# A change to a kernel

A Trainium2 kernel in Tile for eight cores. Each change is traced through the code before it is run; then its result is given, and at the end why.

## The inputs

From the reference program:

~~~python
D_MODEL = 1024
BATCH = 1
SEQ = 1024
DEPTH = 1
N_META = 16
CHUNK = 128
PAD = CHUNK - N_META
HEAD_DIM = 64
SB_HEADS = 4
SB_W = SB_HEADS * HEAD_DIM
SSD_HEADS = 8
SSD_W = SSD_HEADS * HEAD_DIM
SSD_GROUPS = 2
SSD_STATE = 128
SSD_CONV = 4
SSD_CONV_DIM = SSD_W + 2 * SSD_GROUPS * SSD_STATE
HG_HEADS = 4
HG_DK = 64
HG_DV = 64
HG_W = HG_HEADS * HG_DV
D_MIX = SB_W + SSD_W + HG_W
D_FF = 4 * D_MODEL
EPS = 1e-6
TINY = 1e-30
IN_SIZES = (SB_W, SB_W, SB_W,
            SSD_W, SSD_W, SSD_GROUPS * SSD_STATE, SSD_GROUPS * SSD_STATE, SSD_HEADS,
            HG_HEADS * HG_DK, HG_HEADS * HG_DK, HG_W, HG_W)
D_IN = 3 * SB_W + 2 * SSD_W + 2 * SSD_GROUPS * SSD_STATE + SSD_HEADS + 2 * HG_HEADS * HG_DK + 2 * HG_W
kernel_name = 'hymba_sb_ssd_hgrn2_block'
_first_inputs = setup_float32
_narrow_inputs = setup_float32
~~~

The reference program's inputs, by name, type and shape, before any split over the cores:

~~~text
x: bfloat16 [1, 1024, 1024]
meta_tokens: bfloat16 [16, 1024]
hg_lb_logits: bfloat16 [1, 256]
norm_mix_w: bfloat16 [1, 1024]
w_in: bfloat16 [1, 1024, 3336]
sb_q_norm: bfloat16 [1, 64]
sb_k_norm: bfloat16 [1, 64]
sb_out_norm: bfloat16 [1, 4, 64]
ssd_conv_w: bfloat16 [1, 4, 1024]
ssd_conv_b: bfloat16 [1, 1024]
ssd_dt_bias: bfloat16 [1, 8]
ssd_A_log: bfloat16 [1, 8]
ssd_D: bfloat16 [1, 8]
ssd_norm_w: bfloat16 [1, 2, 256]
hg_out_norm: bfloat16 [1, 4, 64]
w_out: bfloat16 [1, 1024, 1024]
norm_mlp_w: bfloat16 [1, 1024]
w_up: bfloat16 [1, 1024, 4096]
w_down: bfloat16 [1, 4096, 1024]
~~~

## The kernel

This version passes the check below. Parts that the changes do not touch are left out, as marked.

~~~python
import ml_dtypes
import numpy as np
import concourse.bass as bass
from concourse import mybir
from concourse.replica_groups import get_cc_xor_peer_info
F32 = mybir.dt.float32
BF = mybir.dt.bfloat16
ACT = mybir.ActivationFunctionType
ALU = mybir.AluOpType
AX = mybir.AxisListType
GROUPS = [list(range(8))]
EPS = 1e-6
NEG = -1e30
NT = 147
OWN = 19
LOG_TINY = 69.07755278982137
NUP = 4
HG_LEVELS = [64, 32, 16, 8, 4, 2, 1]
LOG_EXP = "natural_log_exp_and_others"
EXP_TANH = "exp_and_others"
def input_shard_spec():
    return {}
def _head_table():
    i = np.arange(128)
    blk = (i[:, None] // 64 == i[None, :] // 64) / 64.0
    return np.concatenate([np.eye(128), blk, np.full((128, 128), 1.0 / 1024)], axis=1)
def _bf16_table():
    i = np.arange(128)
    later = (i[:, None] > i[None, :]).astype(np.float64)
    strict = np.where(i[:, None] < i[None, :], 0.0, NEG)
    neg = np.where(i[:, None] <= i[None, :], 0.0, NEG)
    hg = np.zeros((128, 6, 32))
    s = (i % 32)[:, None]
    t = np.arange(32)[None, :]
    for n, b in enumerate([16, 8, 4, 2, 1]):
        hg[:, n] = (s // (2 * b) == t // (2 * b)) & (s % (2 * b) < b) & (t % (2 * b) >= b)
    hg[:, 5] = s == t
    return dict(later=later, upto=1.0 - later, strict=strict, neg=neg, hg=hg.reshape(128, 192))
def _core_table():
    t = np.zeros((8, 32), np.float32)
    for c in range(8):
        for s in range(8):
            t[c, 2 + s] = 0.0 if s < c else NEG
            t[c, 10 + s] = 1.0 if s < c else 0.0
    return t
def _sel_table():
    t = np.zeros((8, 19, 19))
    for c in range(8):
        t[c] = np.eye(19)
        if c == 0:
            for j in range(3):
                t[0, 16 + j, 16 + j] = 0.0
                t[0, 13 + j, 16 + j] = 1.0
    return t.reshape(8 * 19, 19)
def kernel(tc, ins, outs):
    with tc.manual_schedule():
        _body(tc, ins, outs)
def _body(tc, ins, outs):
    nc = tc.nc
    out = outs[0]
    V, A, G, T, SY = nc.vector, nc.scalar, nc.gpsimd, nc.tensor, nc.sync
    with tc.sbuf_pool(name="sb", bufs=1) as sb, tc.psum_pool(name="ps", bufs=1) as pp:
        def maker(pool):
            def f(shape, dt, name):
                return pool.tile(shape, dt, name=name, tag=name)
            return f
        S = maker(sb)
        pe = tc.sbuf_pool(name="early", bufs=1)
        SE = maker(pe.__enter__())
        def P(shape, dt=F32):
            return pp.tile(shape, dt, name="bank", tag="bank", bufs=5)
        def X(shape, dt=F32):
            return pp.tile(shape, dt, name="aux", tag="aux", bufs=3)
        def dram(a, name):
            return nc.inline_tensor(a, name=name)
# ... lines 76 to 78 left out
        parts = _bf16_table()
        cat = np.concatenate(list(parts.values()), axis=1).astype(bfd)
        tab_d = dram(cat, "tab_bf")
        sel_d = dram(_sel_table().astype(bfd), "tab_sel")
# ... lines 83 to 85 left out
        reset[:, :, 0] = 0.0
        f32cat = np.concatenate([tri, np.ones((128, 128), np.float32), reset.reshape(128, 80)], axis=1)
        tf_d = dram(f32cat, "tab_f32")
        core_d = dram(_core_table(), "tab_core")
        x = ins["x"]
        w_in = ins["w_in"]
        hgbuf = S([128, 3072], F32, "hgbuf")
        wqkv = hgbuf[:].bitcast(BF).rearrange("p (k n) -> p k n", k=8)
        def load_qkv(c0, ks):
            for k in ks:
                SY.dma_start(out=wqkv[:, k : k + 4, c0 : c0 + 256], in_=w_in[0, k * 128 : (k + 4) * 128, c0 : c0 + 256].rearrange("(k p) n -> p k n", p=128))
        ht = S([128, 384], BF, "ht")
        A.dma_start(out=ht[:], in_=head_d[:, :])
        ident, blk, mean_ = ht[:, 0:128], ht[:, 128:256], ht[:, 256:384]
        A.preload_act_table_set(LOG_EXP)
        nw = SE([16, 128], BF, "nw")
        G.dma_start(out=nw[0:8, :], in_=ins["norm_mix_w"][0].rearrange("(t p) -> t p", p=128))
        G.dma_start(out=nw[8:16, :], in_=ins["norm_mlp_w"][0].rearrange("(t p) -> t p", p=128))
        x2 = SE([19, 1024], BF, "x2")
        G.dma_start(out=x2[0:16, :], in_=ins["meta_tokens"][:, :])
        small = SE([34, 128], BF, "small")
        G.dma_start(out=small[32:33, :].rearrange("o (a b) -> o a b", a=2), in_=ins["sb_q_norm"][:, :].unsqueeze(1).to_broadcast([1, 2, 64]))
        G.dma_start(out=small[33:34, :].rearrange("o (a b) -> o a b", a=2), in_=ins["sb_k_norm"][:, :].unsqueeze(1).to_broadcast([1, 2, 64]))
        G.dma_start(out=small[0:32, :], in_=ins["ssd_conv_w"][0].rearrange("j (t p) -> (j t) p", p=128))
        cb8 = SE([128, 128], BF, "cb8")
        V.memset(cb8[:], 0.0)
        G.dma_start(out=cb8[0:8, :], in_=ins["ssd_conv_b"][0].rearrange("(t p) -> t p", p=128))
        b8 = S([128, 24], BF, "b8")
        G.dma_start(out=b8[:, 0:8], in_=ins["ssd_dt_bias"][0:1, :].to_broadcast([128, 8]))
        G.dma_start(out=b8[:, 8:16], in_=ins["ssd_A_log"][0:1, :].to_broadcast([128, 8]))
        G.dma_start(out=b8[:, 16:24], in_=ins["ssd_D"][0:1, :].to_broadcast([128, 8]))
        pid = nc.sync.partition_id()
        xo = S([128, 1024], BF, "xo")
        SY.dma_start(out=xo[:], in_=x[0, bass.ds(pid * 128, 128), :])
        SY.dma_start(out=x2[16:19, :], in_=x[0, bass.ds((pid * 128 + 1021) % 1024, 3), :])
        sel = SE([19, 19], BF, "sel")
        SY.dma_start(out=sel[:], in_=sel_d[bass.ds(pid * 19, 19), :])
        load_qkv(256, [0, 4])
        load_qkv(0, [0, 4])
        load_qkv(512, [0, 4])
        cc = S([128, 32], F32, "cc")
        def load_w(t, c0, n, ks):
            for k in ks:
                SY.dma_start(out=t[:, k, :], in_=w_in[0, k * 128 : (k + 1) * 128, c0 : c0 + n])
        tf = S([128, f32cat.shape[1]], F32, "tf")
        tab = S([128, cat.shape[1]], BF, "tab")
        abuf = S([128, 8256], BF, "abuf")
        wd = abuf[:].rearrange("p (k n) -> p k n", k=8)
        load_w(wd, 2304, 1032, range(8))
        SY.dma_start(out=tf[:], in_=tf_d[:, :])
        SY.dma_start(out=tab[:], in_=tab_d[:, :])
        SY.dma_start(out=cc[:], in_=core_d[bass.ds(pid, 1), :].to_broadcast([128, 32]))
        triu, onesf = tf[:, 0:128], tf[:, 128:256]
        reset10 = tf[:, 256:336]
        wx = SE([128, 8, 1024], BF, "wx")
        pos = {}
        o = 0
        for k, v in parts.items():
            pos[k] = tab[:, o : o + v.shape[1]]
            o += v.shape[1]
        later, upto, strict, neg = (pos[k] for k in ("later", "upto", "strict", "neg"))
        hgm = pos["hg"].rearrange("p (a b) -> p a b", a=6)
        wz = SE([128, 8, 512], BF, "wz")
        nsb = S([128, 256], BF, "nsb")
        nssd = S([128, 512], BF, "nssd")
        nhg = S([128, 256], BF, "nhg")
        wo = S([128, 8, 1024], BF, "wo")
        def load_up(tile, g):
            for k in range(0, 8, 2):
                SY.dma_start(out=tile[:, k : k + 2, :], in_=ins["w_up"][0, k * 128 : (k + 2) * 128, g * 512 : (g + 1) * 512].rearrange("(k p) n -> p k n", p=128))
        wup = {}
        for g in range(NUP):
            wup[g] = S([128, 8, 512], BF, "wup%d" % g)
        def load_later():
            for k in range(0, 8, 2):
                SY.dma_start(out=wz[:, k : k + 2, :], in_=w_in[0, k * 128 : (k + 2) * 128, 768:1280].rearrange("(k p) n -> p k n", p=128))
            for k in range(8):
                SY.dma_start(out=wo[:, k, :], in_=ins["w_out"][0, k * 128 : (k + 1) * 128, :])
            for g in range(NUP):
                load_up(wup[g], g)
        eps = S([128, 1], F32, "eps")
        V.memset(eps[:], EPS)
        def rsqrt(dst, src, scale):
            A.activation(dst, src, ACT.Ln, bias=eps[0 : src.shape[0], :], scale=scale)
            A.activation(dst, dst, ACT.Exp, scale=-0.5)
        diag = SE([128, 8, 4, 128], BF, "diag")
        zt = diag[:, 0].rearrange("p a b -> p (a b)")
        V.memset(zt, 0.0)
        def warm(n):
            pz_ = P([128, 512])
            for _ in range(n):
                T.matmul(pz_[:], lhsT=zt[:, 0:128], rhs=zt, start=True, stop=True)
        warm(8)
        dtr = S([128, 16], F32, "dtr")
        V.memset(dtr[:], 0.0)
        u = SE([128, 8, 150], BF, "u")
        G.memset(u[:, :, 0:3], 0.0)
        mine2f = S([128, 8, 42], F32, "mine2")
        mine2 = mine2f[:].bitcast(BF)
        every2f = S([128, 9, 42], F32, "every2")
        every2 = every2f[:].bitcast(BF)
        mine3f = S([128, 8, 42], F32, "mine3")
        mine3 = mine3f[:].bitcast(BF)
        every3f = S([128, 8, 42], F32, "every3")
        every3 = every3f[:].bitcast(BF)
        land2 = S([128, 8, 256], BF, "land2")
        first = S([128, 8], F32, "first")
        mhalf = S([128, 4], F32, "mhalf")
        G.memset(mhalf[:], -0.5)
        G.memset(first[:], 0.0)
        G.memset(first[:, 0:1], 1.0)
        G.memset(every2f[:, 0, :], 0.0)
        spm = S([128, 512], BF, "spm")
        G.memset(spm[:], 0.0)
        rowsm = SE([128, 768], BF, "rowsm")
        G.memset(rowsm[:], 0.0)
        xwm = SE([128, 512], BF, "xwm")
        G.memset(xwm[:], 0.0)
        pt = P([128, 16], BF)
        T.transpose(pt[:], nw[:], ident[0:16, 0:16])
        nwc = S([128, 16], F32, "nwc")
        V.tensor_copy(out=nwc[:], in_=pt[:])
        pxo = [X([128, 4, 128], BF) for _ in range(2)]
        for k in range(8):
            T.transpose(pxo[k // 4][:, k % 4, :], xo[:, k * 128 : (k + 1) * 128], ident)
        pxm = X([128, 8, 19])
        for k in range(8):
            T.matmul(pxm[:, k, :], lhsT=x2[:, k * 128 : (k + 1) * 128], rhs=sel[:], start=True, stop=True, skip_group_check=True)
        warm(2)
        orow = S([128, 1024], BF, "orow")
        msr = S([128, 2], F32, "msr")
        V.memset(msr[:], 1.0)
        V.scalar_tensor_tensor(out=orow[:], in0=xo[:], scalar=1.0, in1=xo[:], op0=ALU.mult, op1=ALU.mult, accum_out=msr[:, 0:1])
        xh = SE([128, 8, NT], BF, "xh")
        xl = SE([128, 8, NT], BF, "xl")
        ym = SE([128, 8, 19], F32, "ym")
        V.tensor_tensor(out=ym[:], in0=pxm[:], in1=nwc[:, 0:8].unsqueeze(2).to_broadcast([128, 8, 19]), op=ALU.mult)
        V.scalar_tensor_tensor(out=orow[0:19, :], in0=x2[:], scalar=1.0, in1=x2[:], op0=ALU.mult, op1=ALU.mult, accum_out=msr[0:19, 1:2])
        A.activation(xh[:, 0, OWN:NT], pxo[0][:, 0, :], ACT.Copy, scale=nwc[:, 0:1])
        A.activation(xh[:, 1, OWN:NT], pxo[0][:, 1, :], ACT.Copy, scale=nwc[:, 1:2])
        A.activation(xh[:, :, 0:OWN], ym[:], ACT.Copy)
        for k in range(2, 8):
            A.activation(xh[:, k, OWN:NT], pxo[k // 4][:, k % 4, :], ACT.Copy, scale=nwc[:, k : k + 1])
        mrh = S([128, 2], BF, "mrh")
        mrl = S([128, 2], BF, "mrl")
        rsqrt(msr[:], msr[:], 1.0 / 1024)
        for k in range(8):
            V.scalar_tensor_tensor(out=xl[:, k, OWN:NT], in0=pxo[k // 4][:, k % 4, :], scalar=nwc[:, k : k + 1], in1=xh[:, k, OWN:NT], op0=ALU.mult, op1=ALU.subtract)
            if k == 0:
                V.tensor_tensor(out=xl[:, :, 0:OWN], in0=ym[:], in1=xh[:, :, 0:OWN], op=ALU.subtract)
            if k == 3:
                V.tensor_copy(out=mrh[:], in_=msr[:])
                V.tensor_tensor(out=mrl[:], in0=msr[:], in1=mrh[:], op=ALU.subtract)
        thf = SE([128, 8 * NT], F32, "th")
        th = thf[:].rearrange("p (a b) -> p a b", a=8)
        mine = S([128, 768], BF, "mine")
        mk = mine[:, 0:512].rearrange("p (a b c) -> p a b c", a=2, b=2)
        km = S([128, 2, 2, 16], BF, "km")
        qh = S([128, 2, 128], BF, "qh")
        ql = S([128, 2, 128], BF, "ql")
        rbc = SE([128, NT], F32, "rbc")
        rr = SE([128, 2, NT], F32, "rr")
        def proj_pass(ps, c0, lo_col, src, ts=(0, 1)):
            for t in ts:
                for k in range(8):
                    w = wqkv[:, k, c0 + t * 128 : c0 + (t + 1) * 128]
                    T.matmul(ps[:, t, :], lhsT=w, rhs=src[:, k, lo_col:NT], start=(k == 0 and t == 0 and src is xh), stop=(k == 7 and src is xl), skip_group_check=True)
        def scale_rows(ps, lo_col, name):
            n = NT - lo_col
            nrm = SE([128, 2, n], F32, "n" + name)
            V.tensor_tensor(out=nrm[:], in0=ps[:], in1=rbc[:, lo_col:NT].unsqueeze(1).to_broadcast([128, 2, n]), op=ALU.mult)
            sq = SE([128, 2, n], BF, "sq" + name)
            A.activation(sq[:], nrm[:], ACT.Square)
            return nrm, sq
        def head_rsqrt(sq, n):
            pss = P([128, 2, n])
            T.matmul(pss[:], lhsT=blk, rhs=sq[:], start=True, stop=True)
            r = rr[:, :, 0:n]
            rsqrt(r, pss[:], 1.0)
            return r
        pk = P([128, 2, NT])
# ... lines 267 to 276 left out
        V.tensor_copy(out=cols[:], in_=pt[:])
        proj_pass(pk, 256, 0, xl)
        xn = SE([128, 8, NT], BF, "xn")
        def norm_k(k):
            V.scalar_tensor_tensor(out=xn[:, k, OWN:NT], in0=pxo[k // 4][:, k % 4, :], scalar=nwc[:, k : k + 1], in1=rbc[:, OWN:NT], op0=ALU.mult, op1=ALU.mult)
# ... lines 282 to 288 left out
        V.tensor_tensor(out=xn[:, :, 0:OWN], in0=ym[:], in1=rbc[:, 0:OWN].unsqueeze(1).to_broadcast([128, 8, OWN]), op=ALU.mult)
        rk = head_rsqrt(sqk, NT)
        proj_pass(pqr, 0, OWN, xl)
        V.scalar_tensor_tensor(out=nk[:], in0=nk[:], scalar=cols[:, 33:34], in1=rk, op0=ALU.mult, op1=ALU.mult)
        V.tensor_copy(out=mk[:, :, 0, :], in_=nk[:, :, OWN:NT])
        V.tensor_tensor(out=mk[:, :, 1, :], in0=nk[:, :, OWN:NT], in1=mk[:, :, 0, :], op=ALU.subtract)
        def row_proj(ps, w, c0, n, own=True):
            lo_t, hi_t = (OWN, NT) if own else (0, 128)
            for k in range(8):
                T.matmul(ps, lhsT=xn[:, k, lo_t:hi_t], rhs=w[:, k, c0 : c0 + n], start=(k == 0), stop=(k == 7))
        def make_diag(eng, ts):
            for t in ts:
                for j in range(4):
                    eng.tensor_scalar(out=diag[:, t, j, :], in0=ident, scalar1=cols[:, j * 8 + t : j * 8 + t + 1], scalar2=0.5, op0=ALU.mult, op1=ALU.mult)
        every = S([128, 8, 768], BF, "every")
        with tc.collective(replica_groups=GROUPS, shared_outs=[every[:]], sems=2) as co:
# ... lines 305 to 310 left out
            co.remote_dma_broadcast_einops(every[:, :, 512:768], mine[:, 512:768], remote_sem=co.sems[1], repeat="R p f -> S p R f")
            G.dma_start(out=nsb[:], in_=ins["sb_out_norm"][:, :, :].rearrange("o a b -> o (a b)").to_broadcast([128, 256]))
            G.dma_start(out=nssd[:], in_=ins["ssd_norm_w"][:, :, :].rearrange("o a b -> o (a b)").to_broadcast([128, 512]))
            G.dma_start(out=nhg[:], in_=ins["hg_out_norm"][:, :, :].rearrange("o a b -> o (a b)").to_broadcast([128, 256]))
# ... lines 315 to 320 left out
        V.tensor_scalar(out=qwc[:], in0=cols[:, 32:33], scalar1=0.125, scalar2=None, op0=ALU.mult)
        V.tensor_copy(out=km[:, :, 0, :], in_=nk[:, :, 0:16])
        V.tensor_tensor(out=km[:, :, 1, :], in0=nk[:, :, 0:16], in1=km[:, :, 0, :], op=ALU.subtract)
        rq = head_rsqrt(sqq, 128)
        V.scalar_tensor_tensor(out=nq[:], in0=nq[:], scalar=qwc[:], in1=rq, op0=ALU.mult, op1=ALU.mult)
        V.tensor_copy(out=qh[:], in_=nq[:])
        V.tensor_tensor(out=ql[:], in0=nq[:], in1=qh[:], op=ALU.subtract)
# ... lines 328 to 330 left out
        A.activation(aneg[:], b8[:, 8:16], ACT.Exp)
        A.preload_act_table_set("softplus")
        vm = S([16, 256], BF, "vm")
        A.activation(vm[:], pvm[0:16, :], ACT.Copy)
        V.tensor_scalar(out=cb8[:], in0=cb8[:], scalar1=0.5, scalar2=None, op0=ALU.mult)
# ... lines 336 to 342 left out
        def d_step(k):
            st, sp_ = k == 0, k == 7
            for t in range(2):
                T.matmul(pf[:, t, :], lhsT=wd[:, k, 264 + t * 128 : 264 + (t + 1) * 128], rhs=xn[:, k, :], start=(st and t == 0), stop=sp_, skip_group_check=True)
            T.matmul(pdt[:, 0:8], lhsT=xn[:, k, OWN:NT], rhs=wd[:, k, 0:8], start=st, stop=sp_)
            T.matmul(pdm, lhsT=xn[:, k, 0:128], rhs=wd[:, k, 0:8], start=st, stop=sp_, skip_group_check=True)
            T.matmul(pim, lhsT=xn[:, k, 0:128], rhs=wd[:, k, 520:776], start=False, stop=sp_, skip_group_check=True)
            for t in range(2):
                T.matmul(pq[:, t, :], lhsT=wd[:, k, 8 + t * 128 : 8 + (t + 1) * 128], rhs=xn[:, k, OWN:NT], start=(st and t == 0), stop=sp_, skip_group_check=True)
            T.matmul(pig[:], lhsT=xn[:, k, OWN:NT], rhs=wd[:, k, 520:1032], start=st, stop=sp_)
        for k in range(4):
            d_step(k)
        sp = S([128, 8, 512], BF, "sp")
        def z_pair(slots, out_aps, biases, n, diag_mask=False):
# ... lines 357 to 361 left out
            for si, kap in enumerate(slots):
                for hp in range(2):
                    for khl, qt in ((0, qh), (1, qh), (0, ql)):
                        for par, z in ((0, za), (1, zb)):
                            r0, r1 = par * 64, par * 64 + 64
                            first = khl == 0 and qt is qh and not diag_mask
                            T.matmul(z[:, si, hp, :], lhsT=kap[r0:r1, hp, khl, :], rhs=qt[r0:r1, hp, :], start=first, stop=(qt is ql), skip_group_check=diag_mask)
            for si in range(len(slots)):
                for par, z in ((0, za), (1, zb)):
                    kw = {} if biases[si] is None else dict(bias=biases[si])
                    A.activation(out_aps[si][:, par * 256 : par * 256 + 256].rearrange("p (a b) -> p a b", a=2), z[:, si], ACT.Softplus, **kw)
        ek = every[:, :, 0:512].rearrange("p r (a b c) -> p r a b c", a=2, b=2)
        def z_slots(s0, s1):
            z_pair([ek[:, s] for s in range(s0, s1)], [sp[:, s, :] for s in range(s0, s1)], [cc[:, 2 + s : 3 + s] for s in range(s0, s1)], 128)
# ... lines 376 to 379 left out
        pi, pg = pig[:, 0:256], pig[:, 256:512]
        V.tensor_tensor(out=dtr[:, 0:8], in0=pdt[:, 0:8], in1=b8[:, 0:8], op=ALU.add)
        V.tensor_tensor(out=dtr[0:16, 8:16], in0=pdm[0:16, :], in1=b8[0:16, 0:8], op=ALU.add)
        dt2 = S([128, 16], F32, "dt2")
        nl = S([128, 2, NT], F32, "nl")
        A.activation(dt2[:], dtr[:], ACT.Softplus)
        A.activation(nl[:], pf[:], ACT.Softplus, scale=-1.0)
        graw = SE([128, 256], F32, "graw")
        V.tensor_copy(out=graw[:], in_=pg)
# ... lines 389 to 392 left out
        V.tensor_tensor(out=pa[:], in0=dt, in1=aneg[:], op=ALU.mult)
        pam = S([16, 8], F32, "pam")
        V.tensor_tensor(out=pam[:], in0=dtm, in1=aneg[0:16, :], op=ALU.mult)
        nah = S([128, 8], BF, "nah")
        V.tensor_scalar(out=nah[:], in0=pa[:], scalar1=-1.0, scalar2=None, op0=ALU.mult)
        nal = S([128, 8], BF, "nal")
        V.scalar_tensor_tensor(out=nal[:], in0=pa[:], scalar=-1.0, in1=nah[:], op0=ALU.mult, op1=ALU.subtract)
        vi = S([128, 256], BF, "vi")
        V.tensor_copy(out=vi[:], in_=pi)
        qraw = SE([128, 2, 128], F32, "qraw")
        V.tensor_copy(out=qraw[:], in_=pq[:])
        spf = S([128, 2, NT], F32, "spf")
        V.tensor_tensor(out=spf[:], in0=pf[:], in1=nl[:], op=ALU.add)
        kg = S([128, 2, NT], BF, "kg")
        G.tensor_scalar(out=nsb[:], in0=nsb[:], scalar1=-1.0, scalar2=None, op0=ALU.mult)
        G.tensor_scalar(out=nssd[:], in0=nssd[:], scalar1=0.5, scalar2=None, op0=ALU.mult)
        G.tensor_scalar(out=nhg[:], in0=nhg[:], scalar1=0.25, scalar2=None, op0=ALU.mult)
# ... lines 410 to 413 left out
        def decay_matrix(g):
            sgm = X([128, 4, 128])
            T.matmul(sgm[:], lhsT=ident, rhs=neg.unsqueeze(1).to_broadcast([128, 4, 128]), start=True, stop=False, skip_group_check=True)
            for j in range(4):
                h = g * 4 + j
                for n_ in (nah, nal):
                    T.matmul(sgm[:, j, :], lhsT=n_[:, h : h + 1].to_broadcast([128, 128]), rhs=upto, start=False, stop=(n_ is nal and j == 3), skip_group_check=True)
            return sgm
        def decay_exp(g):
            A.activation(dec[g][:], dec[g][:], ACT.Exp)
# ... lines 424 to 433 left out
        V.tensor_scalar(out=nl[:], in0=nl[:], scalar1=LOG_TINY, scalar2=None, op0=ALU.min)
        for t in range(2):
            V.tensor_tensor_scan(out=cn[:, t, :], data0=onesf, data1=nl[:, t, OWN:NT], initial=0.0, op0=ALU.mult, op1=ALU.add)
        cm = S([128, 2, 16], F32, "cm")
        for t in range(2):
            V.tensor_tensor_scan(out=cm[:, t, :], data0=onesf[:, 0:16], data1=nl[:, t, 0:16], initial=0.0, op0=ALU.mult, op1=ALU.add)
        acs = S([128, 16], F32, "acs")
        V.tensor_copy(out=acs[:], in_=pc[:, 0:16])
        acm = S([16, 16], F32, "acm")
        V.tensor_copy(out=acm[:], in_=pc[0:16, 16:32])
        wend = S([128, 8], F32, "wend")
        V.tensor_tensor(out=wend[:], in0=acs[:, 0:8], in1=acs[:, 8:16], op=ALU.subtract)
        wendm = S([16, 8], F32, "wendm")
        V.tensor_tensor(out=wendm[:], in0=acm[:, 0:8], in1=acm[:, 8:16], op=ALU.subtract)
        de = SE([128, 2, 144], F32, "de")
        V.tensor_tensor(out=de[:, :, 0:128], in0=cn[:, :, 127:128].to_broadcast([128, 2, 128]), in1=cn[:], op=ALU.subtract)
        V.tensor_tensor(out=de[:, :, 128:144], in0=cm[:, :, 15:16].to_broadcast([128, 2, 16]), in1=cm[:], op=ALU.subtract)
        G.memset(land2[:], 0.0)
        G.tensor_copy(out=mine2f[:, :, 40], in_=acs[:, 8:16])
        G.tensor_copy(out=mine2f[:, :, 41].rearrange("p (a q) -> p a q", a=2), in_=cn[:, :, 127:128].to_broadcast([128, 2, 4]))
        dl = hgbuf[:, 0:2048].rearrange("p (a b) -> p a b", a=8)
        el = hgbuf[:, 2048:3072].bitcast(BF).rearrange("p (a b) -> p a b", a=8)
        cnf = cn[:].rearrange("p a b -> p (a b)")
        for n, b in enumerate(HG_LEVELS):
# ... lines 458 to 463 left out
        V.tensor_copy(out=dl[:, 7, :], in_=cnf)
        for g, sgm in enumerate((sg0, sg1)):
            V.tensor_tensor(out=dec[g][:], in0=sgm[:], in1=acs[:, g * 4 : g * 4 + 4].unsqueeze(2).to_broadcast([128, 4, 128]), op=ALU.add)
        z_slots(4, 6)
        z_slots(6, 7)
        A.preload_act_table_set(EXP_TANH)
        ee = SE([128, 2, 144], BF, "ee")
        A.activation(ee[:], de[:], ACT.Exp, scale=-1.0)
        A.activation(kg[:], spf[:], ACT.Exp, scale=-1.0)
        A.activation(wend[:], wend[:], ACT.Exp)
        A.activation(wendm[:], wendm[:], ACT.Exp)
        A.activation(mine2f[:, :, 40:42], mine2f[:, :, 40:42], ACT.Exp, scale=-1.0)
        tq = SE([128, 2, 128], BF, "tq")[:]
        A.activation(tq, qraw[:], ACT.Tanh, scale=0.5)
        A.activation(el, dl, ACT.Exp, scale=-1.0)
        sg = S([128, 256], F32, "sg")
        A.activation(sg[:], graw[:], ACT.Tanh, scale=0.5)
        ea = S([128, 8], F32, "ea")
        A.activation(ea[:], acs[:, 0:8], ACT.Exp, scale=-1.0)
        ggs, ws = {}, {}
        order = [7, 6, 5, 4, 3, 2, 1, 0, 8]
        abf = abuf[:].bitcast(F32)
        def gexp(n):
            s = order[n]
            np_ = 16 if s == 8 else 128
            ggs[n] = abf[0:np_, (n % 4) * 512 : (n % 4 + 1) * 512]
            A.activation(ggs[n], spm[0:16, :] if s == 8 else sp[:, s, :], ACT.Exp, scale=-1.0)
        sz = S([128, 512], F32, "sz")
        groups = ((0, 3), (3, 6), (6, 8))
# ... lines 493 to 498 left out
        for (t0, t1), ps in zip(groups, pu):
            V.tensor_copy(out=u[:, t0:t1, 3:150], in_=ps[:])
        G.memset(hgbuf[:, 1024:1280], 0.0)
        G.tensor_scalar(out=sg[:], in0=sg[:], scalar1=1.0, scalar2=None, op0=ALU.add)
        G.tensor_tensor(out=sg[:], in0=sg[:], in1=graw[:], op=ALU.mult)
        G.tensor_tensor(out=sg[:], in0=sg[:], in1=nhg[:], op=ALU.mult)
        ke = SE([128, 2, 144], BF, "ke")
        V.tensor_tensor(out=ke[:, :, 0:128], in0=ee[:, :, 0:128], in1=kg[:, :, OWN:NT], op=ALU.mult)
        V.tensor_tensor(out=ke[:, :, 128:144], in0=ee[:, :, 128:144], in1=kg[:, :, 0:16], op=ALU.mult)
        xbc = S([128, 8, NT], BF, "xbc")
        def conv_mm(t0, t1):
            ps = P([128, t1 - t0, NT])
            for t in range(t0, t1):
                T.matmul(ps[:, t - t0, :], lhsT=cb8[:], rhs=ident[:, t : t + 1].to_broadcast([128, NT]), start=True, stop=False)
                for j in range(4):
                    T.matmul(ps[:, t - t0, :], lhsT=diag[:, t, j, :], rhs=u[:, t, j : j + NT], start=False, stop=(j == 3))
            return ps
        def conv_act(ps, t0, t1):
            A.activation(th[:, t0:t1, :], ps[:], ACT.Tanh)
        def conv_out(ps, t0, t1):
            V.scalar_tensor_tensor(out=xbc[:, t0:t1, :], in0=th[:, t0:t1, :], scalar=1.0, in1=ps[:], op0=ALU.add, op1=ALU.mult)
        qs = S([128, 2, 128], BF, "qs")
        V.scalar_tensor_tensor(out=qs[:], in0=tq, scalar=1.0, in1=qraw[:], op0=ALU.add, op1=ALU.mult)
        kq = abuf[:, 6144:7936].rearrange("p (a b) -> p a b", a=7)
        ko = abuf[:, 7936:8192]
        V.tensor_copy(out=ko.rearrange("p (a b) -> p a b", a=2), in_=kg[:, :, OWN:NT])
        qo = qs[:].rearrange("p a b -> p (a b)")
        def kq_level(n):
            b = HG_LEVELS[n]
            ev = el[:, n, :].rearrange("p (m c) -> p m c", c=2 * b)
            ov = kq[:, n, :].rearrange("p (m c) -> p m c", c=2 * b)
            kv = ko.rearrange("p (m c) -> p m c", c=2 * b)
            qv = qo.rearrange("p (m c) -> p m c", c=2 * b)
            V.tensor_tensor(out=ov[:, :, 0:b], in0=ev[:, :, 0:b], in1=kv[:, :, 0:b], op=ALU.mult)
            V.tensor_tensor(out=ov[:, :, b : 2 * b], in0=ev[:, :, b : 2 * b], in1=qv[:, :, b : 2 * b], op=ALU.mult)
# ... lines 534 to 557 left out
        def z_step(k):
            T.matmul(pz[:], lhsT=xn[:, k, OWN:NT], rhs=wz[:, k, :], start=(k == 0), stop=(k == 7))
# ... lines 560 to 565 left out
        V.tensor_copy(out=rows[:], in_=ptr[:].rearrange("p a b -> p (a b)"))
# ... lines 567 to 577 left out
        def hb(ap, n):
            return ap.unsqueeze(2).to_broadcast([n, 8, 64])
        def h3(ap):
            return ap.rearrange("p (h d) -> p h d", h=8)
        wdt = S([128, 8], F32, "wdt")
        V.tensor_tensor(out=wdt[:], in0=wend[:], in1=dt, op=ALU.mult)
        xwd = SE([128, 512], BF, "xwd")
        V.tensor_tensor(out=h3(xwd[:]), in0=h3(rows[:, 0:512]), in1=hb(wdt[:], 128), op=ALU.mult)
# ... lines 586 to 591 left out
        V.tensor_copy(out=mine2[:, :, 0:64], in_=pst[:].rearrange("p (h d) -> p h d", h=8))
# ... lines 593 to 597 left out
        decay_exp(1)
        A.activation(sz[:], pz[:], ACT.Tanh, scale=0.5)
        ptm = P([128, 6, 128], BF)
        for t in range(6):
            T.transpose(ptm[:, t, :], xbc[:, t, 0:128], ident)
        xdt = S([128, 512], BF, "xdt")
        G.tensor_tensor(out=h3(xdt[:]), in0=h3(rows[:, 0:512]), in1=hb(dt, 128), op=ALU.mult)
# ... lines 605 to 609 left out
        V.tensor_tensor(out=wendm[:], in0=wendm[:], in1=dtm, op=ALU.mult)
        for n in range(3):
            kq_level(n)
        V.scalar_tensor_tensor(out=sz[:], in0=sz[:], scalar=1.0, in1=pz[:], op0=ALU.add, op1=ALU.mult)
        ev_ = every[:, :, 512:768]
        suf = [X([128, 256]) for _ in range(2)]
        osb = X([128, 4, 64])
        eb = abuf[:, 4096:6144].rearrange("p (a b c) -> p a b c", a=2, b=4)
        def suffix(n):
            s = order[n]
            np_ = 16 if s == 8 else 128
            for par in range(2):
                c0 = par * 256
                src = spm[:, c0 : c0 + 256] if s == 8 else sp[:, s, c0 : c0 + 256]
                if n > 0:
                    T.matmul(suf[par][:], lhsT=upto, rhs=sp[:, order[n - 1], c0 : c0 + 256], start=False, stop=False, skip_group_check=True)
                T.matmul(suf[par][:], lhsT=later, rhs=src, start=(n == 0), stop=True, skip_group_check=True)
                j = (2 * n + par) % 4
                E_, w_ = eb[0:np_, 0, j, :], eb[0:np_, 1, j, :]
                A.activation(E_, suf[par][0:np_, :], ACT.Exp, scale=-1.0)
                ws[n, par] = w_
                V.scalar_tensor_tensor(out=w_, in0=ggs[n][:, c0 : c0 + 256], scalar=-1.0, in1=E_, op0=ALU.add, op1=ALU.mult)
        def attend(n):
            s = order[n]
            vsrc = vm[:] if s == 8 else (mine[:, 512:768] if s == 7 else ev_[:, s, :])
            for par in range(2):
                for hp in range(2):
                    h = hp * 2 + par
                    T.matmul(osb[:, h, :], lhsT=ws[n, par][:, hp * 128 : (hp + 1) * 128], rhs=vsrc[:, h * 64 : (h + 1) * 64], start=(n == 0 and h == 0), stop=(n == 8 and h == 3), skip_group_check=True)
        sc = hgbuf[:, 1024:1280].bitcast(BF).rearrange("p (a b) -> p a b", a=4)
        sd = hgbuf[:, 1920:2048].rearrange("p (a b) -> p a b", a=4)
        def hg_levels(par):
            r0, r1 = par * 64, par * 64 + 64
            pd = P([128, 2, 6, 32])
            for hp in range(2):
                for n in range(6):
                    for m in range(4):
                        c0 = hp * 128 + m * 32
                        lt = kq[r0:r1, n + 2, c0 : c0 + 32] if n < 5 else ko[r0:r1, c0 : c0 + 32]
                        rt = kq[r0:r1, n + 2, c0 : c0 + 32] if n < 5 else qo[r0:r1, c0 : c0 + 32]
                        T.matmul(pd[m * 32 : m * 32 + 32, hp, n, :], lhsT=lt, rhs=rt, start=True, stop=True, skip_group_check=True, tile_position=(r0, m * 32))
            po = P([128, 2, 128])
            for hp in range(2):
                c0 = hp * 128
                T.matmul(po[0:64, hp, 64:128], lhsT=kq[r0:r1, 0, c0 : c0 + 64], rhs=kq[r0:r1, 0, c0 + 64 : c0 + 128], start=True, stop=True, skip_group_check=True, tile_position=(r0, 0))
                for m in range(2):
                    c1 = c0 + m * 64
                    T.matmul(po[m * 64 : m * 64 + 32, hp, m * 64 + 32 : m * 64 + 64], lhsT=kq[r0:r1, 1, c1 : c1 + 32], rhs=kq[r0:r1, 1, c1 + 32 : c1 + 64], start=True, stop=True, skip_group_check=True, tile_position=(r0, m * 64))
            md = hgbuf[:, 1536:1920].rearrange("p (h n t) -> p h n t", h=2, n=6)
            for hp in range(2):
                V.tensor_tensor(out=md[:, hp], in0=pd[:, hp], in1=hgm, op=ALU.mult)
            A.activation(sc[0:64, par::2, 64:128], po[0:64, :, 64:128], ACT.Copy)
            for m in range(2):
                A.activation(sc[m * 64 : m * 64 + 32, par::2, m * 64 + 32 : m * 64 + 64], po[m * 64 : m * 64 + 32, :, m * 64 + 32 : m * 64 + 64], ACT.Copy)
            V.tensor_reduce(out=sd[:, par::2, :], in_=md.rearrange("p h n t -> p h t n"), op=ALU.add, axis=AX.X)
        Mt = hgbuf[:, 2048:2560].bitcast(BF).rearrange("p (a b) -> p a b", a=8)
        ydz = hgbuf[:, 0:512]
        sze = hgbuf[:, 512:1024]
        yt = hgbuf[:, 1024:1536]
        stm = S([128, 512], BF, "stm")
        def decay_cb(g):
            G.tensor_tensor(out=Mt[:, g * 4 : g * 4 + 4, :], in0=cb[:, g : g + 1, :].to_broadcast([128, 4, 128]), in1=dec[g][:], op=ALU.mult)
        def prefix():
            for run, c0, c1, w in ((run64, 0, 64, 40), (run16, 64, 80, 41)):
                for c in range(8):
                    st = every2[:, c, c0:c1]
                    if c < 2:
                        V.tensor_copy(out=run[:, c, :], in_=st)
                    else:
                        V.scalar_tensor_tensor(out=run[:, c, :], in0=run[:, c - 1, :], scalar=every2f[:, c, w : w + 1], in1=st, op0=ALU.mult, op1=ALU.add)
                V.tensor_copy(out=mine3[:, :, c0:c1], in_=run)
            for w in (40, 41):
                V.tensor_tensor_scan(out=mine3f[:, :, w], data0=every2f[:, 0:8, w], data1=first[:], initial=0.0, op0=ALU.mult, op1=ALU.add)
        def meta_state():
            psm = P([128, 512])
            for g in range(2):
                T.matmul(psm[:, g * 256 : (g + 1) * 256], lhsT=rowsm[:, 512 + g * 128 : 640 + g * 128], rhs=xwm[:, g * 256 : (g + 1) * 256], start=True, stop=True)
            A.activation(stm[:], psm[:], ACT.Copy)
        run64 = hgbuf[:, 2560:3072].rearrange("p (a b) -> p a b", a=8)
        run16 = hgbuf[:, 1280:1408].rearrange("p (a b) -> p a b", a=8)
        stmw = S([128, 512], BF, "stmw")
        hsmw = S([128, 2, 64], BF, "hsmw")
        with tc.collective(replica_groups=GROUPS, shared_outs=[every2f[:], every3f[:]], sems=2) as co:
            co.remote_dma_broadcast_einops(every2f[:, 1:9, :], mine2f[:], remote_sem=co.sems[0], rearrange="R p S f -> S p R f")
            suffix(0)
            A.activation(cb, pcb[:], ACT.Copy)
            gexp(1)
            decay_cb(0)
            hg_levels(0)
            A.activation(rowsm[0:16, :], ptm[0:16].rearrange("p a b -> p (a b)"), ACT.Copy)
            gexp(2)
            suffix(1)
            attend(0)
            co.wait_inc(co.sems[0], 16, acquire=[every2f[:, 1:9, :]])
            prefix()
            decay_cb(1)
            co.remote_dma_broadcast_einops(every3f[:], mine3f[:], remote_sem=co.sems[1], rearrange="R p S f -> S p R f")
            hg_levels(1)
            gexp(3)
            suffix(2)
            G.tensor_tensor(out=h3(xwm[0:16, :]), in0=h3(rowsm[0:16, 0:512]), in1=hb(wendm[:], 16), op=ALU.mult)
            attend(1)
            gexp(4)
            suffix(3)
            G.tensor_tensor(out=h3(xD[:]), in0=h3(rows[:, 0:512]), in1=hb(b8[:, 16:24], 128), op=ALU.mult)
            for m in range(4):
                G.tensor_copy(out=sc[m * 32 : m * 32 + 32, :, m * 32 : m * 32 + 32], in_=sd[m * 32 : m * 32 + 32])
            attend(2)
            meta_state()
            gexp(5)
            suffix(4)
            G.tensor_tensor(out=h3(sze), in0=h3(sz[:]), in1=hb(ea[:], 128), op=ALU.mult)
            co.wait_inc(co.sems[1], 16, acquire=[every3f[:]])
        pe.__exit__(None, None, None)
        pw = tc.sbuf_pool(name="wup", bufs=1, reuse_waits="tile")
        SW = maker(pw.__enter__())
        for g in range(NUP, 8):
            wup[g] = SW([128, 8, 512], BF, "wup%d" % g)
        pm = tc.sbuf_pool(name="mix", bufs=1, reuse_waits="tile")
        es_m = pm.__enter__()
        SM = maker(es_m)
        for g in range(NUP, 8):
            load_up(wup[g], g)
        G.tensor_tensor(out=h3(stmw[:]), in0=h3(stm[:]), in1=hb(every3f[:, :, 40], 128), op=ALU.mult)
        G.tensor_tensor(out=hsmw[:], in0=hsm[:], in1=every3f[:, 0::4, 41:42].to_broadcast([128, 2, 64]), op=ALU.mult)
        pyd = P([128, 512])
        T.matmul(pyd[:], lhsT=ident, rhs=xD[:], start=True, stop=False, skip_group_check=True)
        for h in range(8):
            T.matmul(pyd[:, h * 64 : (h + 1) * 64], lhsT=Mt[:, h, :], rhs=xdt[:, h * 64 : (h + 1) * 64], start=False, stop=(h == 7), skip_group_check=True)
        attend(3)
        gexp(6)
        suffix(5)
        V.tensor_tensor(out=ydz, in0=pyd[:], in1=sz[:], op=ALU.mult)
        ohg = P([128, 4, 64])
        for h in range(4):
            T.matmul(ohg[:, h, :], lhsT=sc[:, h, :], rhs=vi[:, h * 64 : (h + 1) * 64], start=(h == 0), stop=False, skip_group_check=True)
        attend(4)
        gexp(7)
        suffix(6)
        sss = SM([128, 2], F32, "sss")
        hss = SM([128, 8], F32, "hss")
        hsq = SM([128, 8, 64], F32, "hsq")
        pyo = [None, None]
        def rsqrt_small(ap):
            G.tensor_scalar(out=ap, in0=ap, scalar1=EPS, scalar2=None, op0=ALU.add)
            G.tensor_tensor(out=ap, in0=ap, in1=mhalf[:, 0 : ap.shape[1]], op=ALU.pow)
        def cross_mm(g):
            pyo[g] = P([128, 256])
            T.matmul(pyo[g][:], lhsT=xbc[:, 6 + g, OWN:NT], rhs=every3[:, 4 * g : 4 * g + 4, 0:64], start=True, stop=False)
            T.matmul(pyo[g][:], lhsT=xbc[:, 6 + g, OWN:NT], rhs=stmw[:, g * 256 : (g + 1) * 256], start=False, stop=True)
        def cross_v(g):
            c = slice(g * 256, (g + 1) * 256)
            V.tensor_tensor(out=yt[:, c], in0=pyo[g][:], in1=sze[:, c], op=ALU.mult)
            V.tensor_tensor(out=yt[:, c], in0=yt[:, c], in1=ydz[:, c], op=ALU.add)
        def cross_a(g):
            c = slice(g * 256, (g + 1) * 256)
            ysq = SM([128, 256], BF, "ysq%d" % g)
            A.activation(ysq[:], yt[:, c], ACT.Square, scale=1.0 / 32, accum_out=sss[:, g : g + 1])
        oT = hgbuf[:, 1536:2048].bitcast(BF).rearrange("p (a b) -> p a b", a=8)
        def o_transpose(k0, k1):
            pt = P([128, k1 - k0, 128], BF)
            for k in range(k0, k1):
                T.transpose(pt[:, k - k0, :], orow[:, k * 128 : (k + 1) * 128], ident)
            V.tensor_copy(out=oT[:, k0:k1, :], in_=pt[:])
        for h in range(4):
            for s in range(2):
                rhs = hsmw[:, h // 2, :] if s else every3[:, h // 2 * 4 : h // 2 * 4 + 4, 64:80]
                T.matmul(ohg[:, h, :], lhsT=qg[:, h // 2, h % 2, :], rhs=rhs, start=False, stop=(h == 3 and s == 1), skip_group_check=True)
        cross_mm(0)
        cross_mm(1)
        attend(5)
        gexp(8)
        suffix(7)
        cross_v(0)
        cross_v(1)
        cross_a(0)
        cross_a(1)
        attend(6)
        suffix(8)
        rsqrt_small(sss[:])
        A.activation(hsq[:, 0:4, :], ohg[:], ACT.Square, scale=1.0 / 16)
        V.tensor_reduce(out=hss[:, 0:4], in_=hsq[:, 0:4, :], op=ALU.add, axis=AX.X)
        rsqrt_small(hss[:, 0:4])
        for g in range(2):
            V.scalar_tensor_tensor(out=orow[:, 256 + g * 256 : 512 + g * 256], in0=yt[:, g * 256 : (g + 1) * 256], scalar=sss[:, g : g + 1], in1=nssd[:, g * 256 : (g + 1) * 256], op0=ALU.mult, op1=ALU.mult)
        attend(7)
        attend(8)
        o_transpose(2, 6)
        A.activation(hsq[:, 4:8, :], osb[:], ACT.Square, scale=0.125)
        V.tensor_reduce(out=hss[:, 4:8], in_=hsq[:, 4:8, :], op=ALU.add, axis=AX.X)
        rsqrt_small(hss[:, 4:8])
        for h in range(4):
            V.scalar_tensor_tensor(out=orow[:, 768 + h * 64 : 832 + h * 64], in0=ohg[:, h, :], scalar=hss[:, h : h + 1], in1=sg[:, h * 64 : (h + 1) * 64], op0=ALU.mult, op1=ALU.mult)
        for h in range(4):
            V.scalar_tensor_tensor(out=orow[:, h * 64 : (h + 1) * 64], in0=osb[:, h, :], scalar=hss[:, 4 + h : 5 + h], in1=nsb[:, h * 64 : (h + 1) * 64], op0=ALU.mult, op1=ALU.mult)
        pm.__exit__(None, None, None)
        pl = tc.sbuf_pool(name="late", bufs=1, reuse_waits="tile")
        es_l = pl.__enter__()
        SL = maker(es_l)
        hT = SL([128, 8, 128], BF, "hT")
        h_ = SL([128, 1024], F32, "h_")
        hhi = SL([128, 8, 128], BF, "hhi")
        hlo = SL([128, 8, 128], BF, "hlo")
        ss = SL([128, 1], F32, "ss2")
        uT = sp[:].rearrange("p a (b c) -> p (a b) c", c=128)
        rls = [hgbuf[:, 2048 + j * 512 : 2560 + j * 512] for j in range(2)]
        wdn = [abuf[:, j * 4096 : (j + 1) * 4096].rearrange("p (k n) -> p k n", k=8) for j in range(2)]
        wdn += [SL([128, 8, 512], BF, "wdn%d" % j) for j in range(2)]
        def load_down(tile, f0, c0):
            for f in range(0, 8, 2):
                SY.dma_start(out=tile[:, f : f + 2, :], in_=ins["w_down"][0, (f0 + f) * 128 : (f0 + f + 2) * 128, c0 : c0 + 512].rearrange("(k p) n -> p k n", p=128))
        for j in range(4):
            load_down(wdn[j], j * 8, 0)
        ph = [X([128, 4, 128]) for _ in range(2)]
        for d in range(8):
            T.matmul(ph[d // 4][:, d % 4, :], lhsT=xo[:, d * 128 : (d + 1) * 128], rhs=ident, start=(d % 4 == 0), stop=False, skip_group_check=True)
        def w_out(k0, k1, last):
            for d in range(8):
                for k in range(k0, k1):
                    T.matmul(ph[d // 4][:, d % 4, :], lhsT=wo[:, k, d * 128 : (d + 1) * 128], rhs=oT[:, k, :], start=False, stop=(last and k == k1 - 1), skip_group_check=True)
                if last and d % 4 == 3:
                    for e in range(d - 3, d + 1):
                        if d == 7:
                            A.activation(hT[:, e, :], ph[e // 4][:, e % 4, :], ACT.Copy, scale=nwc[:, 8 + e : 9 + e])
                        else:
                            V.tensor_scalar(out=hT[:, e, :], in0=ph[e // 4][:, e % 4, :], scalar1=nwc[:, 8 + e : 9 + e], scalar2=None, op0=ALU.mult)
        w_out(2, 6, False)
        o_transpose(6, 8)
        o_transpose(0, 2)
        w_out(6, 8, False)
        w_out(0, 2, True)
        def h_split():
            for c in range(2):
                A.activation(hhi[:, c * 4 : c * 4 + 4, :], ph[c][:], ACT.Copy)
                V.tensor_tensor(out=hlo[:, c * 4 : c * 4 + 4, :], in0=ph[c][:], in1=hhi[:, c * 4 : c * 4 + 4, :], op=ALU.subtract)
        def h_rows():
            for c in range(2):
                ps = P([128, 512])
                for d in range(4):
                    for src in (hhi, hlo):
                        T.matmul(ps[:, d * 128 : (d + 1) * 128], lhsT=src[:, c * 4 + d, :], rhs=ident, start=(src is hhi and d == 0), stop=(src is hlo), skip_group_check=True)
                V.tensor_copy(out=h_[:, c * 512 : (c + 1) * 512], in_=ps[:])
            A.activation(hlo[:].rearrange("p a b -> p (a b)"), h_[:], ACT.Square, accum_out=ss[:])
            V.tensor_scalar(out=ss[:], in0=ss[:], scalar1=1.0 / 1024, scalar2=EPS, op0=ALU.mult, op1=ALU.add)
            V.reciprocal(out=ss[:], in_=ss[:])
        def down(ps, f, c0, n):
            w = wdn[f // 8] if c0 == 0 else wup[f // 8]
            o0 = c0 % 512
            T.matmul(ps, lhsT=uT[:, f, :], rhs=w[:, f % 8, o0 : o0 + n], start=(f == 0), stop=(f == 31))
        for g in range(8):
            ps = P([128, 4, 128])
            for f, k in [(f, k) for f in range(4) for k in range(8)] if g else [(f, k) for k in range(8) for f in range(4)]:
                T.matmul(ps[:, f, :], lhsT=wup[g][:, k, f * 128 : (f + 1) * 128], rhs=hT[:, k, :], start=(k == 0 and (g > 0 or f == 0)), stop=(k == 7), skip_group_check=(g == 0))
            rl = rls[g % 2]
            A.activation(rl, ps[:].rearrange("p a b -> p (a b)"), ACT.Relu)
            V.tensor_tensor(out=uT[:, g * 4 : g * 4 + 4, :].rearrange("p a b -> p (a b)"), in0=rl, in1=rl, op=ALU.mult)
            if g < 4:
                load_down(wup[g], g * 8, 512)
            if g == 0:
                h_split()
# ... lines 870 to 872 left out
        def landing(c0, n):
            return every[:, :, c0 : c0 + n] if c0 < 768 else land2[:, :, c0 - 768 : c0 - 768 + n]
        with tc.collective(replica_groups=GROUPS, shared_outs=[every[:], land2[:]], sems=len(pieces)) as co:
            for (c0, n), sem in zip(pieces, co.sems):
                land = landing(c0, n)
                ps = P([128, n])
                for f in range(32):
                    down(ps[:], f, c0, n)
                V.scalar_tensor_tensor(out=land[:, 0, :], in0=ps[:], scalar=ss[:], in1=h_[:, c0 : c0 + n], op0=ALU.mult, op1=ALU.add)
                for arm in tc.SwitchCoreId([mybir.EngineType.Pool], n=128):
                    r = arm.logical % 8
                    base = arm.logical - r
                    to = get_cc_xor_peer_info(arm.logical, r)
                    if r:
                        co.remote_dma(land[:, r, :], land[:, 0, :], remote_sem=sem, pid=to.peer_pid, routing_id=to.peer_routing_id, dma_engine_mask=to.peer_dma_mask)
                    else:
                        if c0 == 0:
                            co.wait_entry_barrier(synchronizes=[every[:, 1:2, 0:1]])
# ... lines 891 to 896 left out
~~~

## The check

Each version is built for the chip and then run in the instruction-level simulator with its race detector on. The run must end, and the outputs must be finite and agree with the reference within bounds. A version can fail by a data race, a semaphore race, a deadlock, NaN or inf, wrong values, a read of memory that it has not written, or a refusal by the build. The simulator fills memory that was never written with NaN and refuses most reads of bytes that still belong to an earlier tile. Tile gives a tile its slot at its first write; tiles of one tag take their slots in the order in which the code first writes them, while other ready work may be reordered; a deadlock over slots is found when the kernel is built.

## Change 1, to the kernel above

~~~diff
--- before.py
+++ after.py
@@ -161,7 +161,7 @@
                 SY.dma_start(out=wz[:, k : k + 2, :], in_=w_in[0, k * 128 : (k + 2) * 128, 768:1280].rearrange("(k p) n -> p k n", p=128))
             for k in range(8):
                 SY.dma_start(out=wo[:, k, :], in_=ins["w_out"][0, k * 128 : (k + 1) * 128, :])
-            for g in range(NUP):
+            for g in range(2):
                 load_up(wup[g], g)
         eps = S([128, 1], F32, "eps")
         V.memset(eps[:], EPS)
@@ -195,6 +195,7 @@
         G.memset(first[:], 0.0)
         G.memset(first[:, 0:1], 1.0)
         G.memset(every2f[:, 0, :], 0.0)
+        G.memset(mine3f[:, 0, :], 0.0)
         spm = S([128, 512], BF, "spm")
         G.memset(spm[:], 0.0)
         rowsm = SE([128, 768], BF, "rowsm")
@@ -670,23 +671,19 @@
         def decay_cb(g):
             G.tensor_tensor(out=Mt[:, g * 4 : g * 4 + 4, :], in0=cb[:, g : g + 1, :].to_broadcast([128, 4, 128]), in1=dec[g][:], op=ALU.mult)
         def prefix():
-            for run, c0, c1, w in ((run64, 0, 64, 40), (run16, 64, 80, 41)):
-                for c in range(8):
-                    st = every2[:, c, c0:c1]
-                    if c < 2:
-                        V.tensor_copy(out=run[:, c, :], in_=st)
-                    else:
-                        V.scalar_tensor_tensor(out=run[:, c, :], in0=run[:, c - 1, :], scalar=every2f[:, c, w : w + 1], in1=st, op0=ALU.mult, op1=ALU.add)
-                V.tensor_copy(out=mine3[:, :, c0:c1], in_=run)
-            for w in (40, 41):
-                V.tensor_tensor_scan(out=mine3f[:, :, w], data0=every2f[:, 0:8, w], data1=first[:], initial=0.0, op0=ALU.mult, op1=ALU.add)
+            V.tensor_copy(out=wup[2][0:1, 0, 0:1], in_=every2[0:1, 1, 0:1])
+            load_up(wup[2], 2)
+            for c in range(1, 8):
+                for c0, c1, w in ((0, 64, 40), (64, 80, 41)):
+                    V.scalar_tensor_tensor(out=mine3[:, c, c0:c1], in0=mine3[:, c - 1, c0:c1], scalar=every2f[:, c, w : w + 1], in1=every2[:, c, c0:c1], op0=ALU.mult, op1=ALU.add)
+                if c == 4:
+                    for w in (40, 41):
+                        V.tensor_tensor_scan(out=mine3f[:, :, w], data0=every2f[:, 0:8, w], data1=first[:], initial=0.0, op0=ALU.mult, op1=ALU.add)
         def meta_state():
             psm = P([128, 512])
             for g in range(2):
                 T.matmul(psm[:, g * 256 : (g + 1) * 256], lhsT=rowsm[:, 512 + g * 128 : 640 + g * 128], rhs=xwm[:, g * 256 : (g + 1) * 256], start=True, stop=True)
             A.activation(stm[:], psm[:], ACT.Copy)
-        run64 = hgbuf[:, 2560:3072].rearrange("p (a b) -> p a b", a=8)
-        run16 = hgbuf[:, 1280:1408].rearrange("p (a b) -> p a b", a=8)
         stmw = S([128, 512], BF, "stmw")
         hsmw = S([128, 2, 64], BF, "hsmw")
         with tc.collective(replica_groups=GROUPS, shared_outs=[every2f[:], every3f[:]], sems=2) as co:
@@ -728,7 +725,8 @@
         pm = tc.sbuf_pool(name="mix", bufs=1, reuse_waits="tile")
         es_m = pm.__enter__()
         SM = maker(es_m)
-        for g in range(NUP, 8):
+        G.tensor_copy(out=wup[3][0:1, 0, 0:1], in_=every3[0:1, 0, 0:1])
+        for g in range(3, 8):
             load_up(wup[g], g)
         G.tensor_tensor(out=h3(stmw[:]), in0=h3(stm[:]), in1=hb(every3f[:, :, 40], 128), op=ALU.mult)
         G.tensor_tensor(out=hsmw[:], in0=hsm[:], in1=every3f[:, 0::4, 41:42].to_broadcast([128, 2, 64]), op=ALU.mult)
@@ -795,11 +793,12 @@
         attend(7)
         attend(8)
         o_transpose(2, 6)
-        A.activation(hsq[:, 4:8, :], osb[:], ACT.Square, scale=0.125)
-        V.tensor_reduce(out=hss[:, 4:8], in_=hsq[:, 4:8, :], op=ALU.add, axis=AX.X)
-        rsqrt_small(hss[:, 4:8])
         for h in range(4):
             V.scalar_tensor_tensor(out=orow[:, 768 + h * 64 : 832 + h * 64], in0=ohg[:, h, :], scalar=hss[:, h : h + 1], in1=sg[:, h * 64 : (h + 1) * 64], op0=ALU.mult, op1=ALU.mult)
+        A.preload_act_table_set(LOG_EXP)
+        for h in range(4):
+            V.scalar_tensor_tensor(out=hsq[:, 4 + h, :], in0=osb[:, h, :], scalar=1.0, in1=osb[:, h, :], op0=ALU.mult, op1=ALU.mult, accum_out=hss[:, 4 + h : 5 + h])
+        rsqrt(hss[:, 4:8], hss[:, 4:8], 1.0 / 64)
         for h in range(4):
             V.scalar_tensor_tensor(out=orow[:, h * 64 : (h + 1) * 64], in0=osb[:, h, :], scalar=hss[:, 4 + h : 5 + h], in1=nsb[:, h * 64 : (h + 1) * 64], op0=ALU.mult, op1=ALU.mult)
         pm.__exit__(None, None, None)
~~~

### Trace

1. Hunks in order.
 - `load_later`: `range(NUP)` becomes `range(2)`, so wup0 and wup1 load there and wup2 and wup3 do not.
 - Added `G.memset(mine3f[:, 0, :], 0.0)`: row 0 of mine3, 42 fp32 words.
 - `prefix()`: a V copy into one wup2 element, `load_up(wup[2], 2)` on SY, the recurrence run directly in bf16 mine3, and both scans moved to c == 4. run64 and run16 (hgbuf columns) are gone.
 - After the collective: a G copy into one wup3 element, then `load_up` for g = 3..7.
 - Tail: the osb square sum moves from A Square, V reduce and G pow to four V `scalar_tensor_tensor` with accum_out, a LOG_EXP preload and `rsqrt` on A.

2. Who fills wup2 and wup3 before the up-projection? `load_up(wup[2], 2)` runs k = 0, 2, 4, 6, covering all eight k rows, and `range(3, 8)` includes 3. Together with `range(2)`, every g from 0 to 7 is loaded exactly once. Both loads are written before the loop `for g in range(8)`, and Tile tracks the read after the write. Closed.

3. Are the one-element gates legal? `V.tensor_copy(out=wup[2][0:1, 0, 0:1], in_=every2[0:1, 1, 0:1])` moves one bf16 value on partition 0, SBUF to SBUF. The source lies in `every2f[:, 1:9, :]`, acquired by `co.wait_inc(co.sems[0], 16, ...)` just before `prefix()`. The first DMA of wup2 covers k = 0..1 and overwrites the element, a tracked write after write. The DMAs for k = 2, 4 and 6 touch other bytes and need no order against the copy. For wup3, `every3[0:1, 0, 0:1]` lies in `every3f[:]`, acquired by the second wait, and G reads and writes SBUF on partition 0 only. Closed.

4. Can the SY queue now close a cycle? SY blocks on the V copy, which needs sems[0]. The first broadcast is issued before that wait and reads mine2f, whose inputs come from compute. The later SY work printed is wup3 to wup7 and load_down; no producer of mine2f or mine3f is printed as depending on those. wup3 waits for a G copy after the sems[1] wait, and the second broadcast reads mine3f, made by V and G alone. No cycle appears on the printed lines.

5. Does the recurrence start from written bytes? At c = 1, in0 is `mine3[:, 0, 0:64]`, which is zero from the memset, so the result is the decay times 0 plus every2[1], the old run[1]. At c = 4, in0 is row 3, written by the previous trip. At c = 7, in0 is row 6. Row 0 stays zero, as before, because every2f row 0 was memset to zero. Same-engine read after write still needs a semaphore, by the Trainium skill's Vector engine page, and Tile supplies it because both accesses name mine3. Closed.

6. Do the scans clash with the rows? bf16 columns 0:80 are fp32 words 0..39, and the scans write words 40 and 41. At index 0 they give every2f[0] · 0 + 1 = 1, then running products, identical to the old lines and merely issued earlier. The memset also zeroes words 40 and 41 of row 0, but it precedes the scans and is tracked. All 8 × 42 words exist before the second broadcast. Closed.

7. Is bf16 carry too coarse? Each trip computes in fp32 and rounds to bf16 on output; the old code rounded once from fp32. At most seven roundings of about 2^-9 relative occur, with older ones multiplied by the decays. The result was sent as bf16 already. This is a modest loss and no accumulator output is bf16. The check's bounds are not printed, so a small risk remains.

8. Does deleting run64 and run16 leave a stale reader? run64 was hgbuf 2560:3072 and run16 1280:1408; only `prefix()` read them. Later users of those columns, `yt` and `rls[1]`, write before reading. Here the removed writes of run64 and run16 take away no value that a remaining line reads. No new tile is allocated anywhere, so space does not grow. Closed.

9. Is the tail scaled equally? The old sum was Σ(osb/8)² = Σosb²/64, then + EPS and pow −0.5. The new one gives Ln(sum/64 + EPS), then Exp(−0.5 ·). `rsqrt` uses `eps[0:128]`, and hss[:, 4:8] is [128, 4] fp32. The set LOG_EXP holds both Ln and Exp, as the Trainium skill's ScalarE page lists, and the printed later A functions are Copy, Square and Relu. The arithmetic is the same, provided the sums are right.

10. Are the operands of the new square legal? The line is `V.scalar_tensor_tensor(out=hsq[:, 4 + h, :], in0=osb[:, h, :], scalar=1.0, in1=osb[:, h, :], ... accum_out=...)`. osb comes from `osb = X([128, 4, 64])`, and X allocates from `pp`, the PSUM pool. So in0 and in1 are both tensor inputs in PSUM, for h = 0, 1, 2, 3. The Trainium skill's PSUM page says a VectorE instruction may take at most one tensor input from PSUM; a second is read as zeros by the chip with no error. Neither exception applies: the scalar is an immediate, and this is no match pair.

11. Could a printed line rescue it? The old A Square took a single PSUM input, and that instruction is removed. Other printed V instructions reading PSUM pair it with SBUF: `cross_v` with sze, `conv_out` with th, `spf` with nl. The self-products on V, `xo` times `xo`, `x2` times `x2` and `rl` times `rl`, are all SBUF. No copy of osb to SBUF is made before the square. So the rule is broken on every schedule.

12. What follows from that? If the build enforces the operand rule, it refuses the instruction. If it lets the instruction through and the second input is read as zero, each sum is 0, `rsqrt` gives (1e-6)^-0.5 = 1000, and orow columns 0:256 are scaled by 1000 instead of by the head's inverse RMS: finite and wrong.

13. Remaining places: reading osb after `attend(8)` is a tracked dependency on T, and nothing later accumulates into it. The V lines for ohg, moved earlier, use hss[:, 0:4], finished before `attend(7)`. Neither adds a fault.

14. Weighing: the loads, gates and recurrence hold, with a minor rounding risk. The double PSUM operand is certain on every schedule, and it is an operand combination the hardware does not allow. The forecast is a refusal by the build, with wrong values as the alternative if no check stands there; a pass would need the tools to ignore the rule.

Verdict before the run: the build refuses it (chance of passing: 17 in 100).

### Result

The version was refused by the build.

~~~text
AssertionError: scalar_tensor_tensor: in0 and in1 cannot both be in PSUM; an instruction reads at most one non-scalar input from PSUM (copy one to SBUF first)
~~~

## Trying a fix

Step 10 found it: the message names `scalar_tensor_tensor` with `in0` and `in1` both in PSUM, which is `osb[:, h, :]` twice. A repair that keeps the square a two-input V instruction must supply one SBUF factor. One copy of `osb` into `hsq[:, 4:8, :]`, already SBUF and fp32, does so and keeps the sums on V.

~~~diff
--- before.py
+++ after.py
@@ -797,6 +797,7 @@
             V.scalar_tensor_tensor(out=orow[:, 768 + h * 64 : 832 + h * 64], in0=ohg[:, h, :], scalar=hss[:, h : h + 1], in1=sg[:, h * 64 : (h + 1) * 64], op0=ALU.mult, op1=ALU.mult)
         A.preload_act_table_set(LOG_EXP)
+        V.tensor_copy(out=hsq[:, 4:8, :], in_=osb[:])
         for h in range(4):
-            V.scalar_tensor_tensor(out=hsq[:, 4 + h, :], in0=osb[:, h, :], scalar=1.0, in1=osb[:, h, :], op0=ALU.mult, op1=ALU.mult, accum_out=hss[:, 4 + h : 5 + h])
+            V.scalar_tensor_tensor(out=hsq[:, 4 + h, :], in0=hsq[:, 4 + h, :], scalar=1.0, in1=osb[:, h, :], op0=ALU.mult, op1=ALU.mult, accum_out=hss[:, 4 + h : 5 + h])
         rsqrt(hss[:, 4:8], hss[:, 4:8], 1.0 / 64)
         for h in range(4):
~~~

Each square now has one SBUF and one PSUM input. The fp32 copy is exact, so the sums are those of `osb` squared, and output over `in0` is element for element, as the `nk` and `sz` lines already do. No tile is added, and `hsq` columns 4:8 have no other user. The build stopped before the race check, so the gates on `wup` and the bf16 recurrence in `mine3` are still untested; that is the main risk. Chance of passing: 82 in 100.

The patched version passed the check.

The run confirms that the patched version builds and ends without a race, with outputs within bounds; it was not run on a chip. The patch cures the fault for the check and adds no more order than the data need. The change is kept whole, at the price of one V copy before the squares. An SBUF factor is needed only if the square stays a two-input V instruction; the one-input ScalarE square of the kernel before the change keeps the rule too. The gates on `wup` and the bf16 recurrence passed with it, though no run tested them alone. No printed line shows a second place to mend.

## Why change 1 failed

The rule that decides the case is that a VectorE instruction may take at most one tensor input from PSUM. It comes from the Trainium skill's PSUM page, and the builder enforces it when the instruction is made. Before the change, `A.activation(hsq[:, 4:8, :], osb[:], ACT.Square, scale=0.125)` squared its single PSUM input on ScalarE, so no second tensor input was needed.

On a chip. The build refuses this version, so no program exists and nothing reaches a chip.

The trace in hindsight. The forecast was right, and by the real cause. Step 10 decided it, by following `osb` back to the PSUM pool and counting two tensor inputs; no printed line rescues it, as step 11 concludes.

Step 11 is false in "Other printed V instructions reading PSUM pair it with SBUF": `V.tensor_copy(out=nwc[:], in_=pt[:])` has one tensor input and no pair. None of the printed ones takes two PSUM inputs.

The result settles the doubt left open in step 12: the builder does enforce the operand rule. The wrong values of that step's second branch were not run. The pass of the patched version, which keeps the bf16 recurrence, settles for this check the rounding risk of step 7. Step 4 rested on the printed lines only. Step 5 credits the zero row 0 of `every2f` for row 0 of `mine3` staying zero; that was the old code's reason, and in the new code it is the added `G.memset(mine3f[:, 0, :], 0.0)`.

To carry over. When a square or product moves from a one-input ScalarE activation to a two-input VectorE instruction, trace both tensor inputs to their pools and check that at most one of them is in PSUM.
